# A change to a kernel

A Trainium2 kernel in Tile. Each change is traced through the code before it is run; then its result is given, and at the end why.

## The inputs

From the reference program:

~~~python
D_MODEL = 1024
BATCH = 1
SEQ = 1024
DEPTH = 1
PLE_DIM = 256
EPS = 1e-6
A_HEAD_DIM = 128
A_HEADS = (D_MODEL // 2) // A_HEAD_DIM
A_DIM = A_HEADS * A_HEAD_DIM
QKV_CONV_WIDTH = 4
CHUNK = 64
POOL_WINDOWS = (2, 4, 8, 16)
POOL_GROUPS = len(POOL_WINDOWS)
POOL_DIM = D_MODEL // 4
POOL_GROUP_DIM = POOL_DIM // POOL_GROUPS
CONV_HEADS = 4
CONV_DIM = D_MODEL // 4
CONV_WIDTH = 3
D_MIX = A_DIM + POOL_DIM + CONV_DIM
IN_SIZES = (A_DIM, A_DIM, A_DIM, A_DIM, A_HEADS, A_HEADS, POOL_DIM, CONV_DIM, CONV_DIM, CONV_DIM)
D_IN = sum(IN_SIZES)
D_FF = -(-8 * D_MODEL // (3 * 256)) * 256
kernel_name = 'hybrid_parallel_deltanet_pool_shortconv'
_drawn_inputs = setup_inputs
def setup_inputs(seed: int = 0) -> dict:
    key = jax.random.key(seed)
    ks = jax.random.split(key, 24)
    f32 = jnp.float32
    nrm = lambda k, shape, scale: jax.random.normal(k, shape, f32) * scale
    dt = jnp.exp(jax.random.uniform(ks[5], (DEPTH, A_HEADS), f32, np.log(1e-3), np.log(1e-1)))
    return {
        'x': nrm(ks[0], (BATCH, SEQ, D_MODEL), 1.0),
        'p': nrm(ks[1], (DEPTH, BATCH, SEQ, PLE_DIM), 1.0),
        'norm1_g': 1.0 + nrm(ks[2], (DEPTH, D_MODEL), 0.02),
        'w_in': nrm(ks[3], (DEPTH, D_MODEL, D_IN), D_MODEL ** -0.5),
        'conv_qkv': nrm(ks[4], (DEPTH, QKV_CONV_WIDTH, 3 * A_DIM), QKV_CONV_WIDTH ** -0.5),
        'a_log': jnp.log(jax.random.uniform(ks[6], (DEPTH, A_HEADS), f32, 1.0, 16.0)),
        'dt_bias': jnp.log(jnp.expm1(dt)),
        'onorm_g': 1.0 + nrm(ks[7], (DEPTH, A_HEAD_DIM), 0.02),
        'pool_w': nrm(ks[8], (DEPTH, POOL_GROUPS, POOL_GROUP_DIM, POOL_GROUP_DIM), POOL_GROUP_DIM ** -0.5),
        'pool_scale': 1.0 + nrm(ks[9], (DEPTH, POOL_DIM), 0.02),
        'sconv_w': nrm(ks[10], (DEPTH, CONV_WIDTH, CONV_DIM), CONV_WIDTH ** -0.5),
        'w_out': nrm(ks[11], (DEPTH, D_MIX, D_MODEL), D_MIX ** -0.5),
        'norm2_g': 1.0 + nrm(ks[12], (DEPTH, D_MODEL), 0.02),
        'w_gate': nrm(ks[13], (DEPTH, D_MODEL, D_FF), D_MODEL ** -0.5),
        'w_up': nrm(ks[14], (DEPTH, D_MODEL, D_FF), D_MODEL ** -0.5),
        'w_down': nrm(ks[15], (DEPTH, D_FF, D_MODEL), D_FF ** -0.5),
        'ple_proj': nrm(ks[16], (DEPTH, PLE_DIM, D_MODEL), PLE_DIM ** -0.5),
        'ple_gate': nrm(ks[17], (DEPTH, D_MODEL, D_MODEL), D_MODEL ** -0.5),
        'final_g': 1.0 + nrm(ks[18], (D_MODEL,), 0.02),
    }
def setup_inputs(seed=0):
    import zlib
    import numpy as np
    out = dict(_drawn_inputs(seed))
    spreads = {}
    factors = {'norm1_g': 2.87,
     'onorm_g': 89.114,
     'pool_scale': 95.486,
     'norm2_g': 14.799,
     'final_g': 24.422,
     'ple_gate': 23.8,
     'p': 8.0,
     'ple_proj': 8.0}
    for name, (base, spread) in spreads.items():
        noise = np.random.default_rng([zlib.crc32(name.encode()), seed]).standard_normal(out[name].shape)
        drawn = base * np.exp(spread * noise) if base else spread * noise
        out[name] = __import__('jax').numpy.asarray(drawn.astype(out[name].dtype))
    for name, factor in factors.items():
        out[name] = (out[name] * factor).astype(out[name].dtype)
    return out
~~~

## The kernel

This version passes the check below. Parts that the changes do not touch are left out, as marked.

~~~python
import heapq
from contextlib import ExitStack
import concourse.bass as bass
import concourse.tile as tile
from concourse import mybir
from concourse.masks import make_identity
from concourse._compat import with_exitstack
F32 = mybir.dt.float32
F32R = mybir.dt.float32r
AF = mybir.ActivationFunctionType
ALU = mybir.AluOpType
PSUM = bass.MemoryType.PSUM
DRAM = bass.MemoryType.DRAM
P = 128
S = 1024
HALF = 512
D = 1024
KT = 8
NH = 4
NT = 8
NFF = 22
EPS = 1e-6
# ... lines 23 to 28 stand in the diff
        self.now, self.seq, self.due, self.free, self.chain = 0.0, 0, [], {}, 0.0
    def left(self):
        return max(0.0, self.chain - self.now) + 0.15
    def lag(self, name):
        return max(0.0, self.free.get(name, 0.0) - self.now) + 0.05
# ... lines 34 to 36 left out
    def take(self, slots):
        for ev in slots.take():
            self.until(ev)
    def spawn(self, gen, delay=0.0):
        self.seq += 1
        heapq.heappush(self.due, (self.now + delay, self.seq, gen))
    def step(self):
        _, _, gen = heapq.heappop(self.due)
# ... lines 45 to 48 left out
        if isinstance(w, tuple):
            ev, delay = w
        elif isinstance(w, Event):
            ev, delay = w, 0.0
        else:
            ev, delay = None, w
        if ev is not None and not ev.done:
            ev.waiting.append((gen, delay))
        else:
            self.spawn(gen, max(delay, ev.at + delay - self.now if ev is not None else 0.0))
# ... lines 59 to 62 left out
    def until(self, *events):
        while not all(e.done for e in events):
            self.now = max(self.now, self.due[0][0])
# ... lines 66 to 79 stand in the diff
        fast = op in ("tensor_scalar", "tensor_copy") and "in_" not in kw
        return 0.07 + n * (0.0083 if op == "reciprocal" else 0.00052 if fast or op == "memset" else 0.00104)
    def __getattr__(self, op):
        f = getattr(self.engine, op)
        if op == "dma_start":
            return f
        def call(*a, **kw):
            fl = self.flow
            fl.chain = max(fl.free.get(self.name, 0.0), fl.now, fl.chain) + self.cost(op, a, kw)
# ... lines 89 to 91 left out
class Event:
    def __init__(self, flow, count=1):
        self.flow, self.count, self.done, self.at, self.waiting = flow, count, False, 0.0, []
    def set(self, delay=0.0):
        self.count -= 1
        self.at = max(self.at, self.flow.now + delay)
        if self.count == 0:
            self.done = True
            for gen, d in self.waiting:
                self.flow.spawn(gen, self.at - self.flow.now + d)
class Slots:
    def __init__(self, flow, n):
        self.flow, self.n, self.queue = flow, n, []
    def take(self):
        if self.n == 0:
            self.queue.append(Event(self.flow))
            yield self.queue[-1]
        else:
            self.n -= 1
    def after(self, n):
        left = [n]
        def used():
            left[0] -= 1
            if left[0] == 0:
                self.give()
        return used
    def give(self):
        if self.queue:
            self.queue.pop(0).set()
        else:
            self.n += 1
# ... lines 123 to 139 left out
):
    nc = tc.nc
    pe, sync = nc.tensor, nc.sync
    ctx.enter_context(tc.manual_schedule())
    fl = Flow()
    vec, act, pool = Engine(fl, nc.vector, "vec"), Engine(fl, nc.scalar, "act"), Engine(fl, nc.gpsimd, "pool")
    const = ctx.enter_context(tc.tile_pool(name="const", bufs=1))
    stg = ctx.enter_context(tc.tile_pool(name="stg", bufs=2))
# ... lines 148 to 163 stand in the diff
    def bank(small=False):
        if small:
            return psB.tile([P, HALF], F32, tag="dn", name=nm("dn"))
        fl.take(mm_slots)
        ps = psA.tile([P, HALF], F32, tag="mm", name=nm("mm"))
# ... lines 169 to 171 left out
        if id(ps) in held:
            held.remove(id(ps))
            mm_slots.give()
    def bc(col, n):
        return col.unsqueeze(2).broadcast_to([col.shape[0], col.shape[1], n])
    def q4(ap):
        return ap.rearrange("p (t c) -> p t c", c=P)
    def half(hf):
        return slice(hf * HALF, (hf + 1) * HALF)
# ... lines 181 to 192 left out
        vec.tensor_tensor(out=lo, in0=raw, in1=hi.bitcast(F32), op=ALU.subtract)
    def split_unit(raw, u=unit):
        hi, lo = u(F32R), u(F32R)
        split(raw, hi, lo)
        return hi, lo
# ... lines 198 to 201 left out
    class Weights:
        def __init__(self, srcs):
            self.srcs, self.raw, self.running, self.ready = list(srcs), [], [], []
        def fetch(self):
            if self.srcs and len(self.raw) < 2:
                src, kind = self.srcs.pop(0)
                raw = stg.tile([P, KT, P], F32, tag="wr", name=nm("wr"))
                sync.dma_start(out=raw, in_=src)
                self.raw.append((raw, kind))
        def split_next(self):
            raw, kind = self.raw.pop(0)
            hi, lo = w_tiles(*kind())
# ... lines 214 to 218 left out
        def prepare(self, n=1):
            for _ in range(n):
                if self.raw:
                    self.running.append(self.split_next())
                    fl.spawn(self.running[-1])
        def next(self):
            while not self.ready:
                for _ in self.running.pop(0):
                    pass
            self.running = [g for g in self.running if g.gi_frame is not None]
            return self.ready.pop(0)
    def mm(out, lhsT, rhs, start, stop):
        pe.matmul(out=out, lhsT=lhsT, rhs=rhs, start=start, stop=stop)
    def products(out, terms, quantum=6):
        n, c = len(terms), 0
        for i, (wh, wl, ah, al) in enumerate(terms):
            for lhsT, rhs in ((wh, ah), (wh, al), (wl, ah)):
                mm(out, lhsT, rhs, i == 0 and lhsT is wh and rhs is ah, i == n - 1 and lhsT is wl)
                c += 1
                if c % quantum == 0 or c == 3 * n:
                    fl.tick(T_R * out.shape[-1] / HALF * (quantum if c % quantum == 0 else c % quantum))
    def gemm(w, acts, order=range(KT), small=False):
        ps = bank(small)
        products(ps, [(w[0][:, k, :], w[1][:, k, :]) + acts[k] for k in order])
        return ps
# ... lines 244 to 257 stand in the diff
    w0 = [w_tiles(), w_tiles(), tuple(big(F32R).rearrange("p (k c) -> p k c", c=P) for _ in range(2))]
# ... lines 259 to 265 stand in the diff
            k, hf = divmod(len(xq), 2)
            x = unit()
            sync.dma_start(out=x, in_=xT[k, :, half(hf)])
# ... lines 269 to 275 stand in the diff
    w0_load(0, ra)
# ... lines 277 to 298 left out
    def x_proc():
        todo = {(0, 0): (0, ra, 0), (0, 1): (1, ra, 0), (1, 0): (2, ra, 0),
                (2, 0): (0, rb, 1), (2, 1): (1, rb, 1), (3, 0): (2, rb, 1)}
        for k in range(KT):
            for hf in range(2):
# ... lines 304 to 308 left out
                hi, lo = unit(F32R), unit(F32R)
# ... lines 310 to 312 left out
                vec.scalar_tensor_tensor(out=lo, in0=x, scalar=g, in1=hi.bitcast(F32),
                                         op0=ALU.mult, op1=ALU.subtract)
                hT[hf][k] = (hi, lo)
                x_ev[k][hf].set(fl.left())
# ... lines 317 to 319 left out
                    pool.tensor_tensor(out=ssq1[hf], in0=ssq1[hf], in1=sq, op=ALU.add)
# ... lines 321 to 327 stand in the diff
            mm(ps[:, t:t + 1], ssq[:, t * P:(t + 1) * P], ones[:, 0:1], True, True)
        fl.pe(n * T_F)
        ms = const.tile([P, 4], F32, tag="ms", bufs=2, name=nm("ms"))
        vec.tensor_scalar(out=ms[:, 0:n], in0=ps[:, 0:n], scalar1=1.0 / D, scalar2=EPS,
                          op0=ALU.mult, op1=ALU.add)
        rs = const.tile([P, 4], F32, tag="rs", bufs=2, name=nm("rs"))
        pool.tensor_tensor(out=rs[:, 0:n], in0=ms[:, 0:n], in1=mhalf[:, 0:n], op=ALU.pow)
        yield fl.left()
        return rs
    def rows(rs, dg, n=4):
        for t in range(n):
            vec.tensor_scalar(out=dg[:, t * P:(t + 1) * P], in0=ident, scalar1=rs[:, t:t + 1],
                              scalar2=None, op0=ALU.mult)
        yield fl.left()
        ps = bank(True)
        mm(ps[:, 0:n * P], ones, dg[:, 0:n * P], True, True)
        fl.pe(n * T_R)
        return ps
# ... lines 346 to 352 left out
        ps = yield from rows(rs1[hf], unit())
# ... lines 354 to 357 left out
    for hf in range(2):
        fl.spawn(rstd1(hf))
    beta, ekl, egl = (small([P, NT, NH], n) for n in ("beta", "ekl", "egl"))
    gce = small([P, 2, 32], "gce")
    gc = gce[:, 0, :].rearrange("p (t h) -> p t h", h=NH)
    egc = gce[:, 1, :].rearrange("p (t h) -> p t h", h=NH)
    gc_d = scr.tile([2, NT, NH, P], F32, name="gc_d")
    w_d = scr.tile([NH, 2, P, HALF], F32, name="w_d")
    gates_done = Event(fl)
    w_done = [Event(fl, 2) for _ in range(NH)]
    def gates(ab_sb):
        yield rs_done[0]
        yield rs_done[1]
        ps = bank(True)
# ... lines 372 to 376 left out
        for hf in range(2):
# ... lines 378 to 385 left out
        vec.tensor_tensor(out=ya, in0=abt[:, :, 0:4], in1=abt[:, :, 8:12], op=ALU.add)
        vec.tensor_tensor(out=yb, in0=abt[:, :, 4:8], in1=abt[:, :, 12:16], op=ALU.add)
        vec.tensor_tensor(out=ya, in0=ya, in1=rep(V_DT), op=ALU.add)
# ... lines 389 to 393 left out
        vec.tensor_scalar(out=den, in0=un, scalar1=2.0, scalar2=None, op0=ALU.add)
        vec.reciprocal(out=den, in_=den)
        vec.tensor_tensor(out=un, in0=un, in1=den, op=ALU.mult)
        vec.tensor_tensor(out=s2, in0=un, in1=un, op=ALU.mult)
        vec.tensor_scalar(out=pol, in0=s2, scalar1=1.0 / 17.0, scalar2=None, op0=ALU.mult)
        for n in (15, 13, 11, 9, 7, 5, 3):
            vec.scalar_tensor_tensor(out=pol, in0=pol, scalar=1.0 / n, in1=s2, op0=ALU.add, op1=ALU.mult)
        vec.scalar_tensor_tensor(out=pol, in0=pol, scalar=1.0, in1=un, op0=ALU.add, op1=ALU.mult)
        vec.tensor_scalar(out=ya, in0=ya, scalar1=0.0, scalar2=None, op0=ALU.max)
        vec.scalar_tensor_tensor(out=ya, in0=pol, scalar=2.0, in1=ya, op0=ALU.mult, op1=ALU.add)
        vec.scalar_tensor_tensor(out=gg, in0=ya, scalar=-1.0,
                                 in1=ea.unsqueeze(1).broadcast_to([P, NT, NH]),
                                 op0=ALU.mult, op1=ALU.mult)
        vec.tensor_scalar(out=beta, in0=beta, scalar1=1.0, scalar2=None, op0=ALU.add)
        vec.reciprocal(out=beta, in_=beta)
        yield fl.left()
        ps = bank(True)
# ... lines 411 to 415 left out
        vec.tensor_copy(out=gce[:, 0, :], in_=ps[:, 0:32])
        vec.tensor_copy(out=gl, in_=ps[:, 32:64])
        act.activation(out=gce[:, 1, :], in_=gce[:, 0, :], func=AF.Exp)
        vec.tensor_tensor(out=ekl.rearrange("p t h -> p (t h)"), in0=gl, in1=gce[:, 0, :], op=ALU.subtract)
# ... lines 420 to 422 left out
        ps = bank(True)
# ... lines 424 to 426 left out
        vec.tensor_copy(out=gcT, in_=ps[0:64, 0:P])
        sync.dma_start(out=gc_d.rearrange("a t h c -> (a t h) c"), in_=gcT)
        gates_done.set()
        ws = []
        todo = [(h, hf) for h in range(NH) for hf in range(2)]
        for h, hf in todo:
            w = unit(shape=(P, 4, P))
# ... lines 434 to 447 stand in the diff
        def evac(ps, hf):
            yield rstd_done[1]
            yield from pre_slots.take()
            t = pre.tile([P, HALF + 3], F32, tag="pre", name=nm("pre"))
            if hf == 0:
                pool.memset(t[:, 0:3], 0.0)
            else:
                act.copy(out=t[:, 0:3], in_=prev[0][:, HALF:HALF + 3])
                used()
            vec.tensor_tensor(out=t[:, 3:], in0=ps, in1=rstdB[hf], op=ALU.mult)
            free(ps)
            prev[0] = t
            a = dst(hf)
            act.activation(out=a, in_=q4(t[:, 0:HALF]), func=AF.Copy, scale=vt[:, tap:tap + 1])
            yield fl.left()
            for i in range(1, 4):
                vec.scalar_tensor_tensor(out=a, in0=q4(t[:, i:i + HALF]),
                                         scalar=vt[:, tap + i:tap + i + 1],
                                         in1=a, op0=ALU.mult, op1=ALU.add)
                yield fl.left()
            used() if hf == 0 else pre_slots.give()
            act.activation(out=a, in_=a, func=AF.Silu)
            ready[hf].set(fl.left())
        return evac
    def z_evac(h):
        def evac(ps, hf):
            t = unit()
            vec.tensor_tensor(out=t, in0=ps, in1=rstdB[hf], op=ALU.mult)
            free(ps)
            act.activation(out=t, in_=t, func=AF.Silu)
            act.dma_start(out=zs_d[h, hf], in_=t)
            z_done[h][hf].set(fl.left() + 2.6)
            yield 0
        return evac
    def events(*shape):
# ... lines 483 to 493 stand in the diff
    zs_d = scr.tile([NH, 2, P, HALF], F32, name="zs_d")
    U = small([P, 2, NT, P], "U")
    EA = small([64, 2, NT, 64], "EA")
    pool.memset(U, 0.0)
    pool.memset(EA, 0.0)
    tmp = small([P, 144], "tmp")
    ld_d = scr.tile([2, 2, NT, 4, 32, 32], F32, name="ld_d")
    td_d = scr.tile([2, 2, 2, NT, 4, 32, 16], F32, name="td_d")
# ... lines 502 to 506 left out
    def transposes(src):
        ps = bank(True)
        for t in range(4):
            pe.transpose(out=ps[:, t * P:(t + 1) * P], in_=src[:, t, :], identity=ident)
        fl.pe(4 * T_T)
        return ps
    def k_prep(h, hf):
# ... lines 514 to 578 stand in the diff
        for g in range(2):
            pool.memset(Tp[64 * g:64 * g + 64].rearrange("p m i -> p (m i)")[:, 16 * g::33], 1.0)
        yield 2.5
        for g in range(2):
            sync.dma_start(out=Lp[64 * g:64 * g + 64], in_=ld_d[pr].rearrange("i t b m j -> (i t b) m j"))
        yield 3.0
        for j in range(31):
            n, c = 31 - j, j // 2 + 1
            tv = tmp[:, 0:n * c].rearrange("p (m i) -> p m i", i=c)
            vec.tensor_tensor(out=tv, in0=Lp[:, j + 1:, j:j + 1].broadcast_to([P, n, c]),
                              in1=Tp[:, j:j + 1, 0:c].broadcast_to([P, n, c]), op=ALU.mult)
            vec.tensor_tensor(out=Tp[:, j + 1:, 0:c], in0=Tp[:, j + 1:, 0:c], in1=tv, op=ALU.subtract)
            yield fl.left()
        E = unit(shape=(P, 2, NT, 32))
        for g in range(2):
            sync.dma_start(out=td_d[pr, g].rearrange("i t b m x -> (i t b) m x"), in_=Tp[64 * g:64 * g + 64])
        Eg = unit(shape=(P, 2, 2 * NT, 16))
        yield 2.2
        sync.dma_start(out=Eg, in_=td_d[pr].rearrange("g i t b m x -> (b m) g (i t) x"))
# ... lines 598 to 603 stand in the diff
            if b < 2:
# ... lines 605 to 607 left out
        for ps, b in ((xa, 0), (xb, 2)):
            lo, up = slice(32 * b, 32 * b + 32), slice(32 * b + 32, 32 * b + 64)
# ... lines 610 to 616 stand in the diff
        act.copy(out=X[64:96, :], in_=xb[64:96, :])
        yield fl.left()
        ya_, yb_ = bank(True), bank(True)
        for ps, b in ((ya_, 0), (yb_, 2)):
            lo = slice(32 * b, 32 * b + 32)
            for i in range(2):
                for t in range(NT):
                    n = (i * NT + t) * 32
                    mm(ps[lo, n:n + 32], E[lo, i, t, :], X[lo, n:n + 32], True, True)
                    if b == 0:
                        mm(ps[32:64, n:n + 32], X[lo, n:n + 32], E[lo, i, t, :], True, True)
# ... lines 628 to 630 left out
        act.mul(U[64:96, :, :, 96:128], c32(yb_[64:96, :]), -1.0)
        act.mul(U[0:32, :, :, 32:64], c32(ya_[0:32, :]), -1.0)
        act.mul(EA[32:64, :, :, 0:32], c32(ya_[32:64, :]), -1.0)
        yield fl.left()
        X2 = [Lp.rearrange("p m i -> p (m i)")[:, i * HALF:(i + 1) * HALF] for i in range(2)]
# ... lines 636 to 642 stand in the diff
        yield fl.left()
        for i in range(2):
            ps = bank(True)
            for t in range(NT):
                mm(ps[0:64, t * 64:(t + 1) * 64], EA[:, i, t, :], X2[i][0:64, t * 64:(t + 1) * 64], True, True)
# ... lines 648 to 674 stand in the diff
        St = [None, None]
        A = [[None, None], [None, None]]
        hs = (2 * pr, 2 * pr + 1)
        for h in hs:
            yield q2_ev[h][0]
            yield q2_ev[h][1]
        for i in range(2):
            yield from att(hs[i], 0, A[i])
        for h in hs:
            yield vb_ev[h][0]
            yield vb_ev[h][1]
        yield u_ev[pr]
        for t in range(NT):
            hf, u = t // 4, t % 4
            if t == 2:
                for i in range(2):
                    fl.spawn(att(hs[i], 1, A[i]), 0.2 + 1.5 * i)
            if u == 2:
                for h in hs:
                    fl.spawn(o_finish(h, hf, finish))
            vt_ = [vb[h][hf][:, u, :] for h in hs]
            if t > 0:
# ... lines 697 to 703 stand in the diff
                                             in1=vt_[i], op0=ALU.mult, op1=ALU.add)
# ... lines 705 to 709 left out
            for i in range(2):
                mm(ps[:, i * P:(i + 1) * P], U[:, i, t, :], r[i], True, True)
            vn = one.tile([P, 2, P], F32, tag="vn", bufs=2, name=nm("vn"))
# ... lines 713 to 715 left out
            So = list(St)
            if t < NT - 1:
# ... lines 718 to 720 left out
                for i, h in enumerate(hs):
                    sn = one.tile([P, P], F32, tag="st", bufs=4, name=nm("st"))
                    if t > 0:
                        vec.scalar_tensor_tensor(out=sn, in0=St[i], scalar=egl[:, t, h:h + 1],
# ... lines 725 to 727 left out
                    St[i] = sn
                fl.pe(2 * T_F)
            state = fl.chain
# ... lines 731 to 737 stand in the diff
                jk = one.tile([P, P], F32, tag="jk", bufs=2, name=nm("jk"))
                act.activation(out=jk, in_=pso[:, i * P:(i + 1) * P], func=AF.Square,
                               accum_out=osq[:, h, t:t + 1])
                act.copy(out=vt_[i], in_=pso[:, i * P:(i + 1) * P])
            fl.pe(2 * T_F)
# ... lines 743 to 753 stand in the diff
        vec.tensor_scalar(out=m, in0=ssk[:, h, 1, sl], scalar1=EPS, scalar2=EPS * P,
                          op0=ALU.add, op1=ALU.mult)
        vec.scalar_tensor_tensor(out=m, in0=osq[:, h, sl], scalar=1.0 / P, in1=m,
                                 op0=ALU.mult, op1=ALU.add)
        pool.tensor_tensor(out=of[:, h, sl], in0=m, in1=mhalf[:, 0:4], op=ALU.pow)
        yield fl.left()
        vec.tensor_tensor(out=vb[h][hf], in0=vb[h][hf], in1=bc(of[:, h, sl], P), op=ALU.mult)
        yield fl.left()
        ps = transposes(vb[h][hf])
        yield 0.2
        vec.scalar_tensor_tensor(out=z, in0=ps, scalar=vt[:, V_ON:V_ON + 1], in1=z,
                                 op0=ALU.mult, op1=ALU.mult)
        yield from finish(h, hf, z)
    mix = [[None] * KT, [None] * KT]
    mx_d = scr.tile([KT, 2, P, HALF], F32, name="mx_d")
    mx_ev = events(KT, 2)
    mix_done = [Event(fl, KT), Event(fl, KT)]
    in_done = events(2)
    def to_dram(k, hf, t):
        pool.dma_start(out=mx_d[k, hf], in_=t)
        mx_ev[k][hf].set(fl.left() + 2.6)
        yield 0
# ... lines 776 to 791 stand in the diff
        bufc, prod, used = {}, {}, pre_slots.after(2)
        c_ev, h_ev = events(2), events(2)
        def use_c(ps, hf):
            t = unit()
# ... lines 796 to 833 left out
    HB = 16
    def pool_evac(c):
        xs = [None]
        n_ev = Event(fl, 2)
        def evac(ps, hf):
            if hf == 0:
                xs[0] = big()
                fl.spawn(pool_rest(c, xs, n_ev))
            vec.tensor_tensor(out=xs[0][:, half(hf)], in0=ps, in1=rstdB[hf], op=ALU.mult)
            free(ps)
            n_ev.set(fl.left())
            yield 0
        return evac
# ... lines 847 to 853 stand in the diff
        vec.tensor_tensor(out=sa[:, 1:], in0=xs[:, 1:], in1=xs[:, :S - 1], op=ALU.add)
        yield fl.left()
        sh = 2
        while sh < lv[1]:
            r = slice(0, P) if sh < lv[0] else slice(64, P)
            for a0, b0 in ((HALF, S), (sh, HALF)):
                tt = unit()
                vec.tensor_tensor(out=tt[r, 0:b0 - a0], in0=sa[r, a0:b0], in1=sa[r, a0 - sh:b0 - sh],
# ... lines 862 to 865 left out
        first = one.tile([P, HB], F32, tag="plf", bufs=1, name=nm("plf"))
        vec.tensor_tensor(out=first, in0=sa[:, 0:HB], in1=vt[:, V_ICNT + c * HB:V_ICNT + (c + 1) * HB],
                          op=ALU.mult)
        vec.tensor_tensor(out=first, in0=first, in1=xs[:, 0:HB], op=ALU.subtract)
        vec.scalar_tensor_tensor(out=sa, in0=sa, scalar=vt[:, V_IWIN + c:V_IWIN + c + 1],
                                 in1=xs, op0=ALU.mult, op1=ALU.subtract)
        vec.tensor_copy(out=sa[:, 0:HB], in_=first)
        yield fl.left()
        for hf in range(2):
            ps = bank(True)
            mm(ps, pw_sb[:, c, :], sa[:, half(hf)], True, True)
            fl.pe(4 * T_R)
# ... lines 878 to 908 stand in the diff
    srcs += [(w_out[j], tuple) for _ in range(2) for j in range(KT)]
    for f in range(NFF):
        srcs += [(w_gate[f], tuple), (w_up[f], tuple),
                 (w_down[f].rearrange("p (j c) -> p j c", c=P), lambda: (wd, "dh", "dl"))]
    srcs += [(ple_proj[k].rearrange("p (j c) -> p j c", c=P), lambda: (wd, "dh", "dl")) for k in range(2)]
    srcs += [(ple_gate[j], tuple) for _ in PLE for j in range(KT)]
    wts = Weights(srcs)
    for h in range(NH):
        for hf in range(2):
            for f in (k_prep, q_prep, v_prep):
                fl.spawn(f(h, hf))
    for pr in range(2):
# ... lines 921 to 924 left out
    assert tuple(b for b, _, _ in blocks[:N0]) == first
# ... lines 926 to 939 left out
        for sl in blocks[b][2]:
            fl.take(sl)
        for hf in range(2):
# ... lines 943 to 948 left out
    vec.tensor_tensor(out=abw[:, :, 8:16], in0=abr, in1=abw[:, :, 0:8].bitcast(F32), op=ALU.subtract)
    ab_sb = [unit(), unit()]
    for hf in range(2):
        ps = bank(True)
        for k in range(KT):
            for i, ab in enumerate((abw, abz)):
                mm(ps[0:16, :], ab[:, k, :], hT[hf][k][i], k + i == 0, k + i == KT)
# ... lines 956 to 963 stand in the diff
        w = wts.next()
        for hf in range(2):
# ... lines 966 to 969 left out
            if blk == blocks[-1][0]:
                in_done[hf].set(0.3)
# ... lines 972 to 975 left out
    x1_ev = [Event(fl, KT), Event(fl, KT)]
    h2_ev = [Event(fl, KT), Event(fl, KT)]
# ... lines 978 to 984 stand in the diff
        vec.tensor_tensor(out=x, in0=ps, in1=xl, op=ALU.add)
        free(ps)
        xl_load(hf * KT + j + 1)
        if j == 0:
            ssq2[hf] = unit()
            act.activation(out=ssq2[hf], in_=x, func=AF.Square)
        else:
            sq = unit()
# ... lines 993 to 996 left out
    def norm2(hf):
        yield x1_ev[hf]
        rs = yield from rstd(ssq2[hf])
        ps = yield from rows(rs, unit())
# ... lines 1001 to 1009 left out
    for hf in range(2):
        fl.until(mix_done[hf])
        fl.spawn(norm2(hf))
        for j in range(KT):
            w = wts.next()
            wts.prepare()
# ... lines 1016 to 1025 stand in the diff
        vec.tensor_tensor(out=x1[hf][j], in0=ps, in1=x1[hf][j], op=ALU.add)
        yield fl.left()
        if last:
            x2[hf][j] = split_unit(x1[hf][j])
            x2_ev[hf].set(fl.left())
    def down(group, last=False):
        for hf in range(2):
            for j in range(KT):
                ps = bank(True)
                products(ps, [(w[0][:, j, :], w[1][:, j, :]) + a[hf] for w, a in group])
                fl.spawn(down_evac(ps, j, hf, last), 0.3)
    def ff_gate(ps, t):
        act.activation(out=t, in_=ps, func=AF.Silu)
        free(ps)
        yield 0
    def ff_up(ps, t, a, hf):
# ... lines 1042 to 1066 stand in the diff
            fl.spawn(ff_gate(ps, ts_[hf]), 0.3)
            if hf == 0:
                wts.prepare()
        wu = wts.next()
        for hf in range(2):
            ps = gemm(wu, h2[hf])
            fl.spawn(ff_up(ps, ts_[hf], a, hf), 0.3)
# ... lines 1074 to 1079 left out
        group.append((wdn, a))
    fl.spawn(p_proc())
    wts.prepare(2)
    fl.tick(2.0)
# ... lines 1084 to 1090 stand in the diff
        vec.tensor_tensor(out=t[:, 0:n], in0=t[:, 0:n], in1=pp[:, 0:n], op=ALU.mult)
        x = x1[hf][j][:, r]
        vec.tensor_tensor(out=x, in0=t[:, 0:n], in1=x, op=ALU.add)
        yield fl.left()
        if j == 0:
            ssq.append(t)
# ... lines 1097 to 1101 left out
        ev.set(fl.left())
    fin = Event(fl, len(PLE))
    def norm3(hf, r, ssq, ev):
# ... lines 1105 to 1111 stand in the diff
            vec.scalar_tensor_tensor(out=x, in0=x, scalar=vt[:, V_FG + j:V_FG + j + 1], in1=ps[:, 0:n],
                                     op0=ALU.mult, op1=ALU.mult)
            sync.dma_start(out=outT[j, :, half(hf)][:, r], in_=x)
            yield fl.left()
        fin.set()
    pw = [wts.next(), wts.next()]
    def embed(hf, r, j):
        ps = bank(True)
# ... lines 1120 to 1125 left out
    for i, (hf, r, j) in enumerate(steps):
        if j == 0:
            ssq, ev = [], Event(fl, KT)
# ... lines 1129 to 1132 left out
        ps = bank()
# ... lines 1134 to 1139 left out
def layout(inputs):
# ... lines 1141 to 1144 left out
    def blocks(w):
# ... lines 1146 to 1177 left out
def kernel(**inputs):
# ... lines 1179 to 1183 left out
    for name, arr in layout(inputs).items():
        arrays[f"in_{name}_dram"] = arr
        args.append(nc.dram_tensor(f"in_{name}_dram", arr.shape, mybir.dt.from_np(arr.dtype),
                                   kind="ExternalInput").ap())
    args.append(nc.dram_tensor("out_0_dram", (KT, P, S), F32, kind="ExternalOutput").ap())
# ... lines 1189 to 1193 left out
~~~

## The check

Each version is built for the chip and then run in the instruction-level simulator with its race detector on. The run must end, and the outputs must be finite and agree with the reference within bounds. A version can fail by a data race, a semaphore race, a deadlock, NaN or inf, wrong values, a read of memory that it has not written, or a refusal by the build. The simulator fills memory that was never written with NaN and refuses most reads of bytes that still belong to an earlier tile. Tile gives a tile its slot at its first write; tiles of one tag take their slots in the order in which the code first writes them, while other ready work may be reordered; a deadlock over slots is found when the kernel is built. The race detector takes semaphore waits and drains, with what follows from them, as order. Queue order serves between TensorE's matmuls and transposes, except in the row-tile case below; on another engine it does not order a compute instruction's write after an earlier compute instruction's read, whatever the distance. It also counts as data races, when nothing orders them, two engines on one PSUM bank and 32-partition quadrant, reads included; two matmuls from different row tiles of one tiling mode into one bank and quadrant; and two Pool instructions in which different Q7 cores both read or both write the same 16 partitions, the cores being counted from each operand's start partition. A wait on an engine's compute instruction covers its earlier compute instructions. Most reads of SBUF or PSUM bytes last written under another tensor's name are refused, padding included.

## Change 1, to the kernel above

~~~diff
--- before.py
+++ after.py
@@ -23,6 +23,7 @@
 V_N1, V_N2, V_FG, V_TAP, V_STAP, V_PS, V_ON = 0, 8, 16, 24, 72, 78, 80
 V_IWIN, V_ICNT, V_ALOG, V_DT = 81, 83, 115, 119
 NV = 123
+SPILL = (2, 3)
 T_R, T_F, T_T, T_32, T_64 = 0.216, 0.223, 0.115, 0.045, 0.1
 class Flow:
     def __init__(self):
@@ -66,14 +67,17 @@
             self.step()
 class Engine:
     def __init__(self, flow, engine, name):
-        self.flow, self.engine, self.name = flow, engine, name
+        self.flow, self.engine, self.name, self.table = flow, engine, name, None
     def cost(self, op, a, kw):
         out = kw.get("out", a[0] if a else None)
         n = 1
         for d in out.shape[1:]:
             n *= d
         if self.name == "act":
-            return 0.08 + 0.00083 * n + 0.1 * sum(not isinstance(kw.get(k, 0.0), float) for k in ("scale", "bias")) \
+            table, extra = kw.get("func"), 0.0
+            if table in (AF.Exp, AF.Silu, AF.Sigmoid) and table != self.table:
+                self.table, extra = table, 1.3
+            return extra + 0.08 + 0.00083 * n + 0.1 * sum(not isinstance(kw.get(k, 0.0), float) for k in ("scale", "bias")) \
                 + 0.1 * ("accum_out" in kw)
         if self.name == "pool":
             return 0.25 + (0.142 if kw.get("op") == ALU.pow else 0.001) * n
@@ -148,16 +152,15 @@
     psA = ctx.enter_context(tc.tile_pool(name="psA", bufs=3, space=PSUM))
     psB = ctx.enter_context(tc.tile_pool(name="psB", bufs=5, space=PSUM))
     scr = ctx.enter_context(tc.tile_pool(name="scr", bufs=1, space=DRAM))
-    gen = ctx.enter_context(tc.tile_pool(name="gen", bufs=49))
-    ldx = ctx.enter_context(tc.tile_pool(name="ldx", bufs=1))
+    gen = ctx.enter_context(tc.tile_pool(name="gen", bufs=68))
     uid = [0]
     def nm(s):
         uid[0] += 1
         return f"{s}_{uid[0]}"
     def unit(dtype=F32, shape=(P, HALF)):
         return gen.tile(list(shape), dtype, tag="u", name=nm("u"))
-    def load(src, tag, pool_, shape=(P, HALF)):
-        t = pool_.tile(list(shape), F32, tag=tag, name=nm(tag))
+    def load(src):
+        t = unit(shape=tuple(src.shape))
         sync.dma_start(out=t, in_=src)
         return t
     mm_slots, held = Slots(fl, 3), set()
@@ -244,14 +247,9 @@
     ph1 = ctx.enter_context(ExitStack())
     one = ph1.enter_context(tc.tile_pool(name="one", bufs=1))
     pre = ph1.enter_context(tc.tile_pool(name="pre", bufs=3))
-    ldz = ph1.enter_context(tc.tile_pool(name="ldz", bufs=4))
-    kq_slots, ldw_slots, pre_slots = Slots(fl, 9), Slots(fl, 3), Slots(fl, 3)
+    big_slots, pre_slots = Slots(fl, 3), Slots(fl, 3)
     def big(dtype=F32):
-        return one.tile([P, S], dtype, tag="kq", bufs=9, name=nm("kq"))
-    def load_wt(src):
-        t = one.tile(list(src.shape), F32, tag="ldw", bufs=3, name=nm("ldw"))
-        sync.dma_start(out=t, in_=src)
-        return t
+        return one.tile([P, S], dtype, tag="big", bufs=3, name=nm("big"))
     def small(shape, name):
         return one.tile(list(shape), F32, name=name)
     N0 = 3
@@ -259,7 +257,7 @@
     raw0 = [stg.tile([P, KT, P], F32, tag="wr", name=nm("wr")) for _ in range(2)]
     raw0.append(big().rearrange("p (k c) -> p k c", c=P))
     for _ in range(3):
-        fl.take(kq_slots)
+        fl.take(big_slots)
     xq = []
     def x_load():
         if len(xq) < 16:
@@ -269,7 +267,7 @@
             xq.append(x)
     def w0_load(b, r):
         sync.dma_start(out=raw0[b][:, r], in_=w_in[first[b], :, r])
-    first = (4, 0, 5)
+    first = (4, 5, 6)
     abr = small([P, KT, 8], "abr")
     ra, rb = slice(0, 4), slice(4, 8)
     sync.dma_start(out=vt, in_=vecs)
@@ -321,7 +319,7 @@
                 x_done[hf].set(fl.left())
                 x_load()
                 yield fl.lag("act")
-        kq_slots.give()
+        big_slots.give()
     def rstd(ssq, n=4):
         ps = bank(True)
         for t in range(n):
@@ -434,14 +432,18 @@
             sync.dma_start(out=w, in_=gc_d[0, hf * 4:hf * 4 + 4, h, :].partition_broadcast(P))
             ws.append(w)
         yield 4.5
-        for (h, hf), w in zip(todo, ws):
-            for t in range(4):
-                vec.tensor_scalar(out=w[:, t, :], in0=w[:, t, :], scalar1=gc[:, hf * 4 + t, h:h + 1],
-                                  scalar2=None, op0=ALU.subtract)
-            act.activation(out=w, in_=w, func=AF.Abs)
-            act.activation(out=w, in_=w, func=AF.Exp, scale=-1.0)
-            act.dma_start(out=q4(w_d[h, hf]), in_=w)
-            w_done[h].set(fl.left() + 2.6)
+        for pr in range(2):
+            batch = list(zip(todo, ws))[4 * pr:4 * pr + 4]
+            for (h, hf), w in batch:
+                for t in range(4):
+                    vec.tensor_scalar(out=w[:, t, :], in0=w[:, t, :], scalar1=gc[:, hf * 4 + t, h:h + 1],
+                                      scalar2=None, op0=ALU.subtract)
+                act.activation(out=w, in_=w, func=AF.Abs)
+                yield fl.lag("act")
+            for (h, hf), w in batch:
+                act.activation(out=w, in_=w, func=AF.Exp, scale=-1.0)
+                act.dma_start(out=q4(w_d[h, hf]), in_=w)
+                w_done[h].set(fl.left() + 2.6)
             yield fl.left()
     def conv_evac(tap, dst, ready):
         prev, used = [None], pre_slots.after(2)
@@ -483,11 +485,14 @@
         if len(shape) == 1:
             return [Event(fl) for _ in range(shape[0])]
         return [events(*shape[1:]) for _ in range(shape[0])]
-    kq = [[None, None] for _ in range(NH)]
+    kT = [[None, None] for _ in range(NH)]
+    qT = [[None, None] for _ in range(NH)]
     vv = [[None, None] for _ in range(NH)]
     vb = [[None, None] for _ in range(NH)]
     kk_ = [[None, None] for _ in range(NH)]
-    L, L_ev = [None] * NH, [Event(fl) for _ in range(NH)]
+    L = [[None, None] for _ in range(NH)]
+    kk_d = scr.tile([NH, 2, P, HALF], F32, name="kk_d")
+    kk_done = [[Event(fl) for _ in range(2)] for _ in range(NH)]
     k_ev, q_ev, v_ev, l_ev, vb_ev, q2_ev, z_done = (events(NH, 2) for _ in range(7))
     ssk = small([P, NH, 2, NT], "ssk")
     bt2, cfr, cfv, osq, of = (small([P, NH, NT], n) for n in ("bt2", "cfr", "cfv", "osq", "of"))
@@ -514,65 +519,65 @@
         yield gates_done
         yield k_ev[h][hf]
         sl = slice(hf * 4, hf * 4 + 4)
-        ps = transposes(kq[h][hf][:, :, 0, :])
+        ps = transposes(kT[h][hf])
         sumsq(ps, h, 0, hf)
-        kk_[h][hf] = unit(shape=(P, 4, P))
-        vec.tensor_tensor(out=kk_[h][hf], in0=q4(ps), in1=bc(ekl[:, sl, h], P), op=ALU.mult)
-        yield fl.left()
+        kk = unit(shape=(P, 4, P))
+        vec.tensor_tensor(out=kk, in0=q4(ps), in1=bc(ekl[:, sl, h], P), op=ALU.mult)
+        yield fl.left()
+        if h in SPILL:
+            sync.dma_start(out=q4(kk_d[h, hf]), in_=kk)
+            kk_done[h][hf].set(2.6)
+        else:
+            kk_[h][hf] = kk
         rk = one.tile([P, 4], F32, tag="rk", bufs=3, name=nm("rk"))
         vec.tensor_scalar(out=rk, in0=ssk[:, h, 0, sl], scalar1=EPS, scalar2=None, op0=ALU.add)
         pool.tensor_tensor(out=rk, in0=rk, in1=mhalf[:, 0:4], op=ALU.pow)
         yield w_done[h]
-        yield from ldw_slots.take()
-        w = load_wt(q4(w_d[h, hf]))
+        w = load(q4(w_d[h, hf]))
         yield 2.7
         vec.tensor_tensor(out=cfv[:, h, sl], in0=rk, in1=beta[:, sl, h], op=ALU.mult)
         vec.tensor_tensor(out=bt2[:, h, sl], in0=cfv[:, h, sl], in1=rk, op=ALU.mult)
         vec.scalar_tensor_tensor(out=cfr[:, h, sl], in0=bt2[:, h, sl], scalar=-1.0, in1=egc[:, sl, h],
                                  op0=ALU.mult, op1=ALU.mult)
-        if hf == 0:
-            yield from kq_slots.take()
-            L[h] = big().rearrange("p (t c) -> p t c", c=P)
-            L_ev[h].set()
-        yield L_ev[h]
+        L[h][hf] = unit(shape=(P, 4, P))
         ps = bank(True)
         for t in range(4):
-            mm(ps[:, t * P:(t + 1) * P], kq[h][hf][:, t, 0, :], kq[h][hf][:, t, 0, :], True, True)
+            mm(ps[:, t * P:(t + 1) * P], kT[h][hf][:, t, :], kT[h][hf][:, t, :], True, True)
         fl.pe(4 * T_F)
         yield 0.3
         for t in range(4):
-            vec.scalar_tensor_tensor(out=L[h][:, hf * 4 + t, :], in0=ps[:, t * P:(t + 1) * P],
+            vec.scalar_tensor_tensor(out=L[h][hf][:, t, :], in0=ps[:, t * P:(t + 1) * P],
                                      scalar=bt2[:, h, hf * 4 + t:hf * 4 + t + 1],
                                      in1=w[:, t, :], op0=ALU.mult, op1=ALU.mult)
-        ldw_slots.give()
         l_ev[h][hf].set(fl.left())
     def q_prep(h, hf):
         yield q_ev[h][hf]
-        ps = transposes(kq[h][hf][:, :, 1, :])
+        ps = transposes(qT[h][hf])
         sumsq(ps, h, 1, hf)
         q2_ev[h][hf].set(fl.left())
     def v_prep(h, hf):
         yield v_ev[h][hf]
         yield l_ev[h][hf]
         ps = transposes(vv[h][hf])
-        vb[h][hf] = unit(shape=(P, 4, P))
+        vb[h][hf] = vv[h][hf]
         vec.tensor_tensor(out=vb[h][hf], in0=q4(ps), in1=bc(cfv[:, h, hf * 4:hf * 4 + 4], P),
                           op=ALU.mult)
         vb_ev[h][hf].set(fl.left())
     u_ev = events(2)
+    scan_done = events(2)
     def pair_solve(pr):
         yield k_ev[2 * pr][0]
-        yield from kq_slots.take()
+        yield from big_slots.take()
         Lt = [None, None]
         Lp = None
         for i in range(2):
             h = 2 * pr + i
-            yield l_ev[h][0]
-            yield l_ev[h][1]
             Lt[i] = L[h]
-            for b in range(4):
-                sync.dma_start(out=ld_d[pr, i, :, b].rearrange("t m j -> m t j"),
-                               in_=L[h][32 * b:32 * b + 32, :, 32 * b:32 * b + 32])
+            for hf in range(2):
+                yield l_ev[h][hf]
+                for b in range(4):
+                    sync.dma_start(out=ld_d[pr, i, 4 * hf:4 * hf + 4, b].rearrange("t m j -> m t j"),
+                                   in_=L[h][hf][32 * b:32 * b + 32, :, 32 * b:32 * b + 32])
         Lp = big().rearrange("p (m i) -> p m i", i=32)
         Tp = unit(shape=(P, 32, 16))
         pool.memset(Tp, 0.0)
@@ -598,6 +603,8 @@
         yield 2.8
         act.copy(out=E.rearrange("p i t (x g) -> p (i t) g x", g=2), in_=Eg.rearrange("p g n x -> p n g x"))
         yield fl.left()
+        if pr > 0:
+            yield scan_done[pr - 1]
         for b in range(4):
             r = slice(32 * b, 32 * b + 32)
             vec.transpose(out=U[r, :, :, 32 * b:32 * b + 32], in_=E[r])
@@ -610,7 +617,7 @@
             for i in range(2):
                 for t in range(NT):
                     n = (i * NT + t) * 32
-                    mm(ps[lo, n:n + 32], Lt[i][up, t, lo], U[up, i, t, up], True, True)
+                    mm(ps[lo, n:n + 32], Lt[i][t // 4][up, t % 4, lo], U[up, i, t, up], True, True)
         fl.pe(32 * T_32)
         X = unit()
         act.copy(out=X[0:32, :], in_=xa[0:32, :])
@@ -636,7 +643,7 @@
         for i in range(2):
             ps = bank(True)
             for t in range(NT):
-                mm(ps[0:64, t * 64:(t + 1) * 64], Lt[i][64:128, t, 0:64], U[64:128, i, t, 64:128], True, True)
+                mm(ps[0:64, t * 64:(t + 1) * 64], Lt[i][t // 4][64:128, t % 4, 0:64], U[64:128, i, t, 64:128], True, True)
             act.copy(out=X2[i][0:64, :], in_=ps[0:64, :])
             fl.pe(8 * T_64)
             yield 0.1
@@ -648,27 +655,25 @@
             act.mul(U[0:64, i, :, 64:128], ps[0:64, :].rearrange("p (t c) -> p t c", c=64), -1.0)
             fl.pe(8 * T_64)
             yield 0.1
-        for _ in range(3):
-            kq_slots.give()
+        big_slots.give()
         u_ev[pr].set(fl.left())
     def att(h, hf, out):
-        yield from ldw_slots.take()
-        yield from ldw_slots.take()
-        w = load_wt(q4(w_d[h, hf]))
-        er = load_wt(gc_d[1, hf * 4:hf * 4 + 4, h, :].partition_broadcast(P))
+        if h in SPILL:
+            yield kk_done[h][hf]
+            kk_[h][hf] = load(q4(kk_d[h, hf]))
+        w = load(q4(w_d[h, hf]))
+        er = load(gc_d[1, hf * 4:hf * 4 + 4, h, :].partition_broadcast(P))
         yield 2.5
         ps = bank(True)
         for t in range(4):
-            mm(ps[:, t * P:(t + 1) * P], kq[h][hf][:, t, 0, :], kq[h][hf][:, t, 1, :], True, True)
+            mm(ps[:, t * P:(t + 1) * P], kT[h][hf][:, t, :], qT[h][hf][:, t, :], True, True)
         fl.pe(4 * T_F)
         yield 0.3
         at = unit(shape=(P, 4, P))
         vec.tensor_tensor(out=at, in0=q4(ps), in1=w, op=ALU.mult)
         pool.affine_select(out=at, in_=at, pattern=[[0, 4], [1, P]], compare_op=ALU.is_ge,
                            fill=0.0, base=0, channel_multiplier=-1)
-        vec.tensor_tensor(out=kq[h][hf][:, :, 1, :], in0=kq[h][hf][:, :, 1, :], in1=er, op=ALU.mult)
-        ldw_slots.give()
-        ldw_slots.give()
+        vec.tensor_tensor(out=qT[h][hf], in0=qT[h][hf], in1=er, op=ALU.mult)
         out[hf] = at
     o_ev = events(NH, 2)
     def pair_scan(pr, finish):
@@ -697,7 +702,7 @@
                 ps = bank(True)
                 r = []
                 for i, h in enumerate(hs):
-                    mm(ps[:, i * P:(i + 1) * P], kq[h][hf][:, u, 0, :], St[i], True, True)
+                    mm(ps[:, i * P:(i + 1) * P], kT[h][hf][:, u, :], St[i], True, True)
                 for i, h in enumerate(hs):
                     r.append(one.tile([P, P], F32, tag="r", bufs=3, name=nm("r")))
                     vec.scalar_tensor_tensor(out=r[i], in0=ps[:, i * P:(i + 1) * P], scalar=cfr[:, h, t:t + 1],
@@ -731,7 +736,7 @@
             pso = bank(True)
             for i, h in enumerate(hs):
                 if t > 0:
-                    mm(pso[:, i * P:(i + 1) * P], kq[h][hf][:, u, 1, :], So[i], True, False)
+                    mm(pso[:, i * P:(i + 1) * P], qT[h][hf][:, u, :], So[i], True, False)
                     fl.pe(T_F)
                 mm(pso[:, i * P:(i + 1) * P], A[i][hf][:, u, :], vn[:, i, :], t == 0, True)
             for i, h in enumerate(hs):
@@ -743,11 +748,12 @@
             if u == 3:
                 for h in hs:
                     o_ev[h][hf].set(fl.left())
-                    kq_slots.give()
+            if t == NT - 1:
+                scan_done[pr].set()
             yield max(0.0, state - fl.now) + 0.15
     def o_finish(h, hf, finish):
         yield z_done[h][hf]
-        z = load(zs_d[h, hf], "ldz", ldz)
+        z = load(zs_d[h, hf])
         yield o_ev[h][hf]
         sl = slice(hf * 4, hf * 4 + 4)
         m = one.tile([P, 4], F32, tag="om", bufs=4, name=nm("om"))
@@ -776,16 +782,13 @@
     def to_mix(k, hf, t):
         yield in_done[hf]
         mix[hf][k] = split_unit(t)
-        if k not in (2, 3, 7):
-            ldw_slots.give()
         mix_done[hf].set(fl.left())
     def reload():
         for hf in range(2):
             yield in_done[hf]
             for k in (4, 5, 6, 0, 1):
                 yield mx_ev[k][hf]
-                yield from ldw_slots.take()
-                t = load_wt(mx_d[k, hf])
+                t = load(mx_d[k, hf])
                 fl.spawn(to_mix(k, hf, t), 2.6)
                 yield fl.left()
     def sconv_evacs(c, finish):
@@ -847,7 +850,7 @@
     def pool_rest(c, xs, n_ev):
         yield n_ev
         xs = xs[0]
-        yield from kq_slots.take()
+        yield from big_slots.take()
         sa = big()
         lv = (2, 4) if c == 0 else (8, 16)
         vec.tensor_copy(out=sa[:, 0:1], in_=xs[:, 0:1])
@@ -878,31 +881,29 @@
             t = unit()
             act.activation(out=t, in_=ps, func=AF.Copy, scale=vt[:, V_PS + c:V_PS + c + 1])
             yield from to_dram(4 + c, hf, t)
-        kq_slots.give()
-        kq_slots.give()
+        big_slots.give()
+        big_slots.give()
     def mk_dst(kind, h):
+        to = {"k": kT, "q": qT, "v": vv}[kind]
         def dst(hf):
-            if kind == "v":
-                vv[h][hf] = unit(shape=(P, 4, P))
-                return vv[h][hf]
-            if kind == "k":
-                kq[h][hf] = big().rearrange("p (t a c) -> p t a c", a=2, c=P)
-            return kq[h][hf][:, :, 0 if kind == "k" else 1, :]
+            to[h][hf] = unit(shape=(P, 4, P))
+            return to[h][hf]
         return dst
     PLE = ((0, 0, HALF), (1, 0, HALF // 2), (1, HALF // 2, HALF))
     blocks = []
+    def qkv(kind, h):
+        b0, ev = {"k": (4, k_ev), "q": (0, q_ev), "v": (8, v_ev)}[kind]
+        blocks.append((b0 + h, conv_evac(V_TAP + (b0 + h) * 4, mk_dst(kind, h), ev[h]), ()))
+    for h in range(NH):
+        qkv("k", h)
+    for h in range(NH):
+        blocks.append((12 + h, z_evac(h), ()))
     for pr in range(2):
-        for h in (2 * pr, 2 * pr + 1):
-            for kind, b0, ev in (("k", 4, k_ev), ("q", 0, q_ev)):
-                blocks.append((b0 + h, conv_evac(V_TAP + (b0 + h) * 4, mk_dst(kind, h), ev[h]),
-                               (kq_slots, kq_slots) if kind == "k" else ()))
-        for h in (2 * pr, 2 * pr + 1):
-            blocks.append((8 + h, conv_evac(V_TAP + (8 + h) * 4, mk_dst("v", h), v_ev[h]), ()))
-        if pr == 0:
-            for h in range(NH):
-                blocks.append((12 + h, z_evac(h), ()))
+        for kind in ("q", "v"):
+            for h in (2 * pr, 2 * pr + 1):
+                qkv(kind, h)
     for c in range(2):
-        blocks.append((16 + c, pool_evac(c), (kq_slots,)))
+        blocks.append((16 + c, pool_evac(c), (big_slots,)))
         ec, eh, eb = sconv_evacs(c, to_dram if c == 0 else to_mix)
         blocks += [(20 + c, ec, ()), (22 + c, eh, ()), (18 + c, eb, ())]
     srcs = [(w_in[b], tuple) for b, _, _ in blocks[N0:]]
@@ -956,8 +957,8 @@
             fl.tick(2 * T_R)
         act.copy(out=ab_sb[hf][0:16, :], in_=ps[0:16, :])
     fl.spawn(gates(ab_sb), 0.6)
-    kq_slots.give()
-    kq_slots.give()
+    big_slots.give()
+    big_slots.give()
     for n, (blk, evac, slots) in enumerate(blocks[N0:]):
         for sl in slots:
             fl.take(sl)
@@ -978,7 +979,7 @@
     xl_ = []
     def xl_load(n):
         if n < 2 * KT:
-            xl_.append(load(xT[n % KT, :, half(n // KT)], "ldx", ldx))
+            xl_.append(load(xT[n % KT, :, half(n // KT)]))
     def out_evac(ps, j, hf):
         xl = xl_.pop(0)
         x = x1[hf][j] = unit()
@@ -1016,10 +1017,7 @@
             ps = gemm(w, mix[hf], order=korder)
             fl.spawn(out_evac(ps, j, hf), 0.3)
     ph1.close()
-    gen2 = ctx.enter_context(tc.tile_pool(name="gen2", bufs=22))
     wd = ctx.enter_context(tc.tile_pool(name="wd", bufs=4))
-    def unit2(dtype=F32):
-        return gen2.tile([P, HALF], dtype, tag="u2", name=nm("u2"))
     x2 = [[None] * KT, [None] * KT]
     x2_ev = [Event(fl, KT), Event(fl, KT)]
     def down_evac(ps, j, hf, last):
@@ -1042,25 +1040,21 @@
         vec.tensor_tensor(out=t, in0=ps, in1=t, op=ALU.mult)
         free(ps)
         yield fl.left()
-        a[hf] = split_unit(t, unit2)
+        a[hf] = split_unit(t)
     pH = [[None, None], [None, None]]
     def p_proc():
-        ps_ = [[load_unit2(pT[k, :, half(hf)]) for k in range(2)] for hf in range(2)]
+        ps_ = [[load(pT[k, :, half(hf)]) for k in range(2)] for hf in range(2)]
         yield 3.0
         for hf in range(2):
             for k in range(2):
-                pH[hf][k] = split_unit(ps_[hf][k], unit2)
+                pH[hf][k] = split_unit(ps_[hf][k])
                 yield fl.left()
         p_ev.set()
-    def load_unit2(src):
-        t = unit2()
-        sync.dma_start(out=t, in_=src)
-        return t
     p_ev = Event(fl)
     group = []
     for f in range(NFF):
         wg = wts.next()
-        ts_, a = [unit2(), unit2()], [None, None]
+        ts_, a = [unit(), unit()], [None, None]
         for hf in range(2):
             fl.until(h2_ev[hf])
             ps = gemm(wg, h2[hf])
@@ -1084,7 +1078,7 @@
     down(group, last=True)
     def gate_evac(ps, pp, j, hf, r, ssq, ev):
         n = r.stop - r.start
-        t = unit2()
+        t = unit()
         act.activation(out=t[:, 0:n], in_=ps[:, 0:n], func=AF.Sigmoid)
         free(ps)
         yield fl.left()
@@ -1105,7 +1099,7 @@
         n = r.stop - r.start
         yield ev
         rs = yield from rstd(ssq[0], n // P)
-        ps = yield from rows(rs, unit2(), n // P)
+        ps = yield from rows(rs, unit(), n // P)
         yield 0.1
         for j in range(KT):
             x = x1[hf][j][:, r]
~~~

### Trace

1. Hunks in order.
- `SPILL = (2, 3)`; `Engine.cost` adds 1.3 when the act table changes: emission order only.
- `gen` goes from `bufs=49` to 68; `ldx`, `ldz`, tag `ldw` and `gen2` go; `load` takes a `unit`.
- Tag `kq` (9 slots of [P, S]) becomes `big` (3 slots) with `big_slots`.
- `first = (4, 5, 6)`; block order becomes k0..k3, z0..z3, then q and v per pair.
- `gates`: Abs, then Exp, in batches of four.
- `kT`, `qT`, `L[h][hf]` become units; `kk` of heads 2 and 3 passes through DRAM `kk_d`.
- `vb[h][hf] = vv[h][hf]` aliases one tile.
- `scan_done[pr - 1]` precedes the `U` writes of pair 1.
- `pair_solve` gives one slot instead of three; the scan gives none.
- `unit2` becomes `unit`.

2. SBUF per partition. A unit is 512 × 4 = 2 KiB and a big tile 4 KiB. `er` and `w` are (P, 4, P), also 2 KiB. Before, in phase 1: gen 98, ldx 2, ldz 8, kq 36, ldw 6, total 150 KiB. After: gen 136, big 12, total 148 KiB. Phase 2 before: 98 + 2 + 44 = 144 KiB; after: 136 KiB. Both phases shrink, so space raises no refusal.

3. Do `first` and the blocks agree? `qkv("k", h)` appends 4, 5, 6, 7, so `blocks[:N0]` is (4, 5, 6) and the assert holds. Taps `V_TAP + (b0 + h) * 4` run from 24 to 24 + 44 + 3 = 71, below `V_STAP` = 72.

4. `big_slots` by hand. Three takes at the start bring it to 0: the two `big(F32R)` of `w0` and `raw0[2]`. `x_proc` gives one, and two gives follow `gates` spawning: 3. Each `pair_solve` takes one (`Lp`) and gives one at its end, after the last `X2` matmul. A pool block takes `xs`, `pool_rest` takes `sa`, and both are given back. Can the slots jam? Worst case: `Lp` of pair 1 and `xs` of c = 0 are held, and `sa` takes the third. `xs` of c = 1 blocks the main loop in `fl.take` until `pool_rest(0)` ends, which needs no further slot. Pair 1 holds `Lp` while waiting for `scan_done[0]`. That scan needs q0, q1, v0, v1, all blocks before the pool blocks, and takes no big slot. At most three big tiles are live in emission order.

5. `gen` has no counter, so the peak of live units must stay at 68. With `tc.manual_schedule()` a unit first written while all 68 still have later readers on the same queue gives a slot deadlock at build. Long-lived in phase 1: `hT` is 2 × 8 × 2 = 32 units until the last block. `rstdB` is made in left-out lines, perhaps 2 more. After k0..k3: `kT` 8, `kk_` of heads 0 and 1 4, `L` 8, total 54. The eight `ws` of `gates` are read by their DMA before `w_done`, and `L` is written after `w_done[h]`. The two overlap only in part: batch 1 (4 units) beside L0, L1. `pair_solve(0)` adds `Tp`, `E`, `Eg`, `X`, at most 3 at once: 57. q0, q1, v0, v1 add 8: 65. L0 and L1 (4 units) end with the solve, and the z blocks give that solve four blocks of time. During scan 0: base 34, `kT` 8, `kk_` 4, L2/L3 4, q and v 8, `A` 2 to 4, `E` of pair 1 1, total 61 to 63. `att` adds `w` and `er` briefly, and `o_finish` adds `z`. If q2, q3, v2, v3 (8 units) all arrive before the first half of scan 0 releases its kT, qT, vb, kk and A (10 units), the count passes 68. If they come after, it stays near 63 to 67. The emission time of each is set by the `Flow` clock and left-out lines, so the printed lines do not fix this peak.

6. Phase 2: 49 + 22 + 1 = 72 slots become 68. Live during the FFN: `x1` 16, `h2` 32, `ts_` 2, `a` 4 per group member; two members and the next set, made before `down(group)` runs, 12: 62. At the end `x2` (32) replaces `h2`, with `x1` 16, `pH` 8 and the last group 8: 64, then `t` and `ssq`. During `w_out`, `mix` and `x1` grow while `mix[0]` frees before `h2[0]` fills: `mix[1]` 16, `x1` 16 and `h2[0]` 16 make 48, plus `xl`, `sq`, `ssq2`. The old pool of 49 carried that phase, so 68 covers it with one or two `xl` added.

7. The spill. `kk` is written by `vec.tensor_tensor`, copied with `sync.dma_start(out=q4(kk_d[h, hf]), in_=kk)`, shapes (P, 4, P) on both sides. `att` yields `kk_done[h][hf]` before `load(q4(kk_d[h, hf]))`, so the write is emitted first and Tile orders the read after it through the `scr` tile. Is `kk_[h][hf]` set before use? For hf = 0 `yield from att` runs before the loop. For hf = 1 `att` is spawned at t = 2 with delays 0.2 and 1.7, and sets `kk_` before its `yield 2.5`. `A[i][1]`, read at t = 4, is set after that yield, so `kk_` is the earlier of the two. The state matmul that reads `kk_` is in left-out lines 718 to 720.

8. The alias `vb = vv`. `transposes(vv[h][hf])` reads all four blocks on TensorE into PSUM. The VectorE write reads that `ps` and so follows all four transposes. Input is PSUM and output SBUF, so the instruction has no overlap of its own. `vv` has no other printed reader.

9. `U` and `EA` are shared by both pairs. With k2 and k3 now early, pair 1 could overwrite `U` during scan 0. `yield scan_done[pr - 1]` stands before the first `vec.transpose(out=U...)`. `scan_done[pr].set()` runs at `t == NT - 1`, after that trip's `mm(..., U[:, i, 7, :], r[i], ...)` is emitted. That write-after-read edge is then tracked on the tile. `EA` is written later still.

10. `tmp` is shared, and both solves may now interleave. Each trip writes `tv` and reads it with no yield between, so the pairs never mix. `ld_d` and `td_d` are indexed by `pr`.

11. `L` indices. `ld_d[pr, i, 4*hf:4*hf+4, b]` as (m, t, j) is 32 × 4 × 32 and matches `L[h][hf][32b:32b+32, :, 32b:32b+32]`. All eight t are covered. `Lt[i] = L[h]` is the list itself, filled before `l_ev[h][hf]`. t = 0, 5, 7 map to `[0][.,0]`, `[1][.,1]`, `[1][.,3]`. Start partitions are unchanged.

12. q and k. `q_prep` transposes `qT` before `att` scales it in place, since `pair_scan` yields all `q2_ev` first. `att` emits its matmul before the scaling. In `gates`, batch 0 is h0, h1 and batch 1 is h2, h3; each tile gets subtract, Abs, Exp, store, and `w_done[h]` counts two sets. `ph1.close()` follows `mix_done[1]`, which needs the pair-1 finishes.

13. Weighing. Indices, data order and space close on printed lines. The riskiest new access is the rewrite of `U` by pair 1, closed by `yield scan_done[pr - 1]`. The open risk is the uncounted `gen` peak of step 5, a possible slot deadlock at build that depends on emission time. The spill, the alias and the q/v order each lower that peak, and the estimate lies just under 68. The forecast is a pass, with deadlock the main alternative.

Verdict before the run: it passes the check (chance of passing: 57 in 100).

### Result

The version deadlocked.

~~~text
DeadlockException: Deadlock detected!
Tile wr_186_983 (needed by I-984, InstDMACopy from kernel.py::212) is waiting for a slot of tag 'wr' of pool 'stg' (bufs=2); all of that tag's slots are held by wr_119_691, wr_159_850.
Tile rk_184_966 (needed by I-967, InstTensorScalarPtr from kernel.py::94) is waiting for a slot of tag 'rk' of pool 'one' (bufs=3); all of that tag's slots are held by rk_148_788, rk_153_811, rk_154_820.
If the tiles on a line above must be live at the same time, raise bufs= for their tag or give some of them another tag.
  line 1183, in kernel: with tile.TileContext(nc) as tc:
~~~

## Trying a fix

`rk_184_966` needs a slot for Vector instruction I-967, but `rk_148_788`, `rk_153_811` and `rk_154_820` hold all three. In `k_prep`, `rk` is written before `yield w_done[h]` and last read by the `bt2` product after it and `yield 2.7`. The change puts k0 to k3 first, so a fourth `k_prep` can write before any of three suspended ones reads. Their reads are then queued on Vector behind I-967: a cycle. The `wr` line, I-984 blocked by `wr_119_691` and `wr_159_850`, likely follows, with splits stuck behind I-967. A repair must cover every suspended writer. `k_prep` is spawned for four heads and two halves, so eight slots suffice, with its order kept. Printed `om` and `plf` uses end before a yield.

~~~diff
--- before.py
+++ after.py
@@ -530,5 +530,5 @@
         else:
             kk_[h][hf] = kk
-        rk = one.tile([P, 4], F32, tag="rk", bufs=3, name=nm("rk"))
+        rk = one.tile([P, 4], F32, tag="rk", bufs=8, name=nm("rk"))
         vec.tensor_scalar(out=rk, in0=ssk[:, h, 0, sl], scalar1=EPS, scalar2=None, op0=ALU.add)
         pool.tensor_tensor(out=rk, in0=rk, in1=mhalf[:, 0:4], op=ALU.pow)
~~~

Eight `k_prep` runs write eight `rk` tiles in all, so none can wait for a slot, and the `wr` wait should vanish with the Vector blockage. Five more 16-byte tiles, even padded, fit the 2 KiB that the change freed in phase 1. The open risks are the `gen` peak near 68 and the five `psB` banks, now that `ldw_slots` no longer limits `k_prep`; either could hide a second deadlock. A pass is somewhat more likely than not. Chance of passing: 64 in 100.

The patched version deadlocked.

~~~text
DeadlockException: Deadlock detected!
Tile wr_333_2002 (needed by I-2003, InstDMACopy from kernel.py::212) is waiting for a slot of tag 'wr' of pool 'stg' (bufs=2); all of that tag's slots are held by wr_305_1778, wr_317_1882.
Tile u_327_1957 (needed by I-1958, InstActivation from kernel.py::94) is waiting for a slot of tag 'u' of pool 'gen' (bufs=68); all of that tag's slots are held by u_100_502, u_102_507, u_104_512, u_109_569, u_112_621, u_114_626, u_135_741, u_141_756, u_147_771, u_156_827, u_158_840, u_167_887, u_217_1179, u_219_1188, u_221_1199, u_223_1208, u_231_1297, u_236_1320, u_240_1368, u_249_1422, u_24_162, u_255_1446, u_257_1455, u_259_1469, u_25_163, u_261_1478, u_271_1545, u_273_1573, u_278_1606, u_287_1663, u_28_175, u_299_1731, u_29_176, u_302_1763, u_309_1800, u_311_1808, u_316_1850, u_320_1897,  [cut]
[cut]
~~~

### A second try, on top of the first

The `rk` fault is gone; the `gen` peak that it hid, step 5's open risk, now shows. `u_327_1957` is first written by Activation I-1958, likely a pair-1 q evacuation, while all 68 units are held; the visible list is cut. Recounted: `hT` 32, `kT` 8, `kk_` 4, `L` 8, pair-0 q and v 8, pair-1 q 3, and likely five of `rstdB`, `Tp`, `Eg` or `A`: 68. The lost `kq_slots` had paced blocks by the scan. `wr_333_2002` behind `wr_305_1778` and `wr_317_1882` likely follows. A repair must bound the peak: hold block q2 until scan 0 is emitted, as the pool block once waited, start `att` after the solve frees `L`, and load `z` after `o_ev`.

~~~diff
--- before.py
+++ after.py
@@ -248,5 +248,5 @@
     one = ph1.enter_context(tc.tile_pool(name="one", bufs=1))
     pre = ph1.enter_context(tc.tile_pool(name="pre", bufs=3))
-    big_slots, pre_slots = Slots(fl, 3), Slots(fl, 3)
+    big_slots, pre_slots, scan_slots = Slots(fl, 3), Slots(fl, 3), Slots(fl, 0)
     def big(dtype=F32):
         return one.tile([P, S], dtype, tag="big", bufs=3, name=nm("big"))
@@ -684,10 +684,10 @@
             yield q2_ev[h][0]
             yield q2_ev[h][1]
-        for i in range(2):
-            yield from att(hs[i], 0, A[i])
         for h in hs:
             yield vb_ev[h][0]
             yield vb_ev[h][1]
         yield u_ev[pr]
+        for i in range(2):
+            yield from att(hs[i], 0, A[i])
         for t in range(NT):
             hf, u = t // 4, t % 4
@@ -751,9 +751,10 @@
             if t == NT - 1:
                 scan_done[pr].set()
+                scan_slots.give()
             yield max(0.0, state - fl.now) + 0.15
     def o_finish(h, hf, finish):
         yield z_done[h][hf]
+        yield o_ev[h][hf]
         z = load(zs_d[h, hf])
-        yield o_ev[h][hf]
         sl = slice(hf * 4, hf * 4 + 4)
         m = one.tile([P, 4], F32, tag="om", bufs=4, name=nm("om"))
@@ -894,5 +895,6 @@
     def qkv(kind, h):
         b0, ev = {"k": (4, k_ev), "q": (0, q_ev), "v": (8, v_ev)}[kind]
-        blocks.append((b0 + h, conv_evac(V_TAP + (b0 + h) * 4, mk_dst(kind, h), ev[h]), ()))
+        blocks.append((b0 + h, conv_evac(V_TAP + (b0 + h) * 4, mk_dst(kind, h), ev[h]),
+                       (scan_slots,) if kind == "q" and h == 2 else ()))
     for h in range(NH):
         qkv("k", h)
~~~

Before q2 the long-lived units are about 62, and solve temporaries bring them to about 66. During scan 0, four `L` units are gone, so `A`, `w`, `er` and pair-1 temporaries again reach about 66. Scan 0 needs only earlier blocks, so the gate cannot wait on itself, and no space is added. Left-out temporaries, weight splits during the wait, the unlimited `reload` loads and the `psB` banks remain risks. A pass is slightly favoured. Chance of passing: 60 in 100.

The patched version passed the check.

The run confirms that the four hunks together, on top of `bufs=8`, end the deadlock; no hunk was tested alone, and the patched version was not run on a chip. The counts near 66 and the five units called likely rest partly on left-out lines. The patch cures the fault and keeps the early k and z blocks. It gives up the overlap of pair 1's q and v blocks with scan 0, of the first `att` calls with the solve, and of each `z` load with the last scan steps of its own half. `gen` still has no counter, so its peak still depends on the `Flow` clock; one taken before each long-lived `unit` is another place to mend.

## Why change 1 failed

A slot frees after its tile's last reader. The rule comes from the messages and from `tc.manual_schedule()` in the code: where that reader, for every slot of the tag, is emitted on the waiting instruction's own queue, behind it, the wait can never end. For `rk` both the new writer and the old tiles' last readers are on VectorE. In the kernel above the order k0, q0, k1, q1, v, z, then k2 likely kept three or fewer `rk` tiles live. Eight slots remove that wait for any timing, since only eight such tiles are made.

The second run shows the same rule on tag `u`, which the first fault had hidden. There the wait closes a cycle once the readers that would free a unit depend on work queued behind the new writer. That these are readers of the solve and the scan is inferred, since the message is cut. Before the change q, k, `L` and `Lp` lay in tiles of tag `kq`, counted by `kq_slots`, which the solve and the scan gave back, and `ldw_slots` bounded the `w` and `er` loads. The change moved all of these but `Lp` into `gen`, which nothing counts.

On a chip. The build stops while the instructions are being ordered, so no program exists and nothing reaches a chip.

The trace in hindsight. No step visited the `rk` tag. Its allocation and the `yield w_done[h]` after it are printed as context in the `k_prep` hunk. Step 1 noted "block order becomes k0..k3", yet step 5 opened with "`gen` has no counter" and counted only that pool. The trace assumed that unchanged small tags keep their old number of live tiles. Counting `k_prep` instances gives up to 8 against `bufs=3`.

The kind, a slot deadlock at build, was foreseen, and step 5 also foresaw the tag of the second one. It said that q2, q3, v2 and v3 arriving before scan 0 releases its tiles would pass 68, and that the printed lines do not fix the peak. Step 13's "just under 68" therefore rested on no fixed count, and the second run showed the pool full. Nothing in the changed code held those blocks back; a peak that only the `Flow` clock keeps down needed a counter or an event, as the patched version has in `scan_slots`.

To carry over. When a change reorders the blocks that start coroutines, list every tag with a fixed `bufs` and no counter whose tile is held across a `yield`, unchanged lines included, and compare `bufs` with the number of instances that can now stand between the write and the last read. Where the number is larger, the wait deadlocks if every read that could free a slot stands behind the waiting write on its queue or depends on something that does. Where a change removes a counter, take the worst order of events for the pool that inherits its tiles, not the likely one.
